# A change to a kernel

A Trainium2 kernel in raw Bass for eight cores. Each change is traced through the code before it is run; then its result is given, and at the end why.

## The inputs

From the reference program:

~~~python
D_MODEL = 1024
BATCH = 8
SEQ = 2048
DEPTH = 1
DEC_BATCH = 16
DEC_SEQ = 2048
MIX_WIDTH = D_MODEL
RET_WIDTH = MIX_WIDTH // 2
SSM_WIDTH = MIX_WIDTH - RET_WIDTH
RET_HEADS = 4
RET_HEAD_DIM = RET_WIDTH // RET_HEADS
RET_CHUNK = 128
ROPE_BASE = 10000.0
SSM_GROUP = 16
SSM_GROUPS = SSM_WIDTH // SSM_GROUP
SSM_STATE = 64
DT_MIN = 1e-3
DT_MAX = 1e-1
D_FF = 2816
CONV_WIDTH = 3
EPS = 1e-6
IN_WIDTH = 4 * RET_WIDTH + SSM_WIDTH
def setup_inputs(seed: int = 0) -> dict:
    key = jax.random.key(seed)
    ks = jax.random.split(key, 24)
    f32 = jnp.float32
    nrm = lambda k, s, sc: jax.random.normal(k, s, f32) * sc
    n_idx = jnp.arange(SSM_STATE, dtype=f32)
    sdir = (DEPTH, 2, SSM_GROUPS)
    return {
        "x_prompt": jax.random.normal(ks[0], (BATCH, SEQ, D_MODEL), f32),
        "x_sample": jax.random.normal(ks[1], (DEC_BATCH, DEC_SEQ, D_MODEL), f32),
        "norm_mix": 1.0 + nrm(ks[2], (DEPTH, D_MODEL), 0.02),
        "w_in": nrm(ks[3], (DEPTH, D_MODEL, IN_WIDTH), D_MODEL ** -0.5),
        "ret_gn_gain": 1.0 + nrm(ks[4], (DEPTH, RET_WIDTH), 0.02),
        "s5_lambda_re": -0.5 + nrm(ks[5], sdir + (SSM_STATE,), 0.01),
        "s5_lambda_im": math.pi * n_idx + nrm(ks[6], sdir + (SSM_STATE,), 0.01),
        "s5_log_dt": jax.random.uniform(ks[7], sdir, f32, math.log(DT_MIN), math.log(DT_MAX)),
        "s5_B_re": nrm(ks[8], sdir + (SSM_STATE, SSM_GROUP), (2 * SSM_GROUP) ** -0.5),
        "s5_B_im": nrm(ks[9], sdir + (SSM_STATE, SSM_GROUP), (2 * SSM_GROUP) ** -0.5),
        "s5_C_re": nrm(ks[10], sdir + (SSM_GROUP, SSM_STATE), SSM_STATE ** -0.5),
        "s5_C_im": nrm(ks[11], sdir + (SSM_GROUP, SSM_STATE), SSM_STATE ** -0.5),
        "s5_D": nrm(ks[12], (DEPTH, SSM_WIDTH), 1.0),
        "s5_glu_w": nrm(ks[13], (DEPTH, SSM_WIDTH, SSM_WIDTH), SSM_WIDTH ** -0.5),
        "s5_glu_b": nrm(ks[14], (DEPTH, SSM_WIDTH), 0.01),
        "w_out": nrm(ks[15], (DEPTH, MIX_WIDTH, D_MODEL), MIX_WIDTH ** -0.5),
        "norm_ffn": 1.0 + nrm(ks[16], (DEPTH, D_MODEL), 0.02),
        "w_up": nrm(ks[17], (DEPTH, D_MODEL, 2 * D_FF), D_MODEL ** -0.5),
        "conv_w": nrm(ks[18], (DEPTH, CONV_WIDTH, 2 * D_FF), CONV_WIDTH ** -0.5),
        "conv_b": nrm(ks[19], (DEPTH, 2 * D_FF), 0.01),
        "w_down": nrm(ks[20], (DEPTH, D_FF, D_MODEL), D_FF ** -0.5),
        "norm_final": 1.0 + nrm(ks[21], (D_MODEL,), 0.02),
    }
~~~

## The kernel

This version passes the check below. Parts that the changes do not touch are left out, as marked.

~~~python
import math
import contextlib
import numpy as np
import concourse.bass as bass
import concourse.mybir as mybir
from concourse.alu_op_type import AluOpType as ALU
from concourse.bass_utils import run_bass_kernel_spmd
F32 = mybir.dt.float32
BF16 = mybir.dt.bfloat16
AF = mybir.ActivationFunctionType
EPS = 1e-6
L = 2048
# ... lines 13 to 20 left out
TWO_PI = 2.0 * math.pi
MAGIC = 12582912.0
SIN_SCALE = 6.283185
# ... lines 24 to 66 left out
        self.top = 0
        self.hw = 0
    def alloc(self, nbytes, dt=BF16, pattern=None, **kw):
        nbytes = (nbytes + 63) // 64 * 64
        off = self.top
        self.top += nbytes
        self.hw = max(self.hw, self.top)
        assert self.top <= self.cap, ("SBUF overflow", self.top, self.cap)
        ap = self.big[:, off // 2:(off + nbytes) // 2]
        if dt is F32:
            ap = ap.bitcast(F32)
        if pattern is not None:
            ap = ap.rearrange(pattern, **kw)
        return ap
def emit(nc, counts):
    def din(name, shape, dt=F32):
        return nc.dram_tensor(name, list(shape), dt, kind="ExternalInput").ap()
# ... lines 84 to 112 left out
    s5sum = nc.dram_tensor("s5sum_s", [128, 16384], BF16).ap()
    s5far = nc.dram_tensor("s5far_s", [128, 16384], BF16).ap()
    CAP = 207 * 1024 + 512
    with contextlib.ExitStack() as st:
        big = st.enter_context(nc.sbuf_tensor("big", [128, CAP // 2], BF16))
        ph = [st.enter_context(nc.psum_tensor("ph%d" % i, [128, 1024], F32)) for i in range(4)]
        M = Mem(big, CAP)
# ... lines 120 to 123 left out
        def pbb(i):
            return pbf(i).bitcast(BF16)
        H0, H1 = slice(0, 64), slice(64, 128)
        ident = M.alloc(256)
# ... lines 128 to 130 left out
        COS = M.alloc(4096)
        SINS = M.alloc(4096)
        Dm = M.alloc(4 * 384 * 4, F32, "p (h n) -> p h n", h=4)
        XI = M.alloc(4096, F32, "p (h n) -> p h n", h=4)
        ZFB = M.alloc(64, F32)
# ... lines 136 to 143 left out
        MBASE = M.top
        def at(kb, nbytes, dt=BF16, pattern=None, **kw):
            M.top = MBASE + int(kb * 1024)
            return M.alloc(nbytes, dt, pattern, **kw)
        CE, CLSC, CMH = 0, 1, 2
        cvals = {CE: EPS, CLSC: LNSC, CMH: -0.5}
        for h in range(4):
            cvals[4 + h] = LN_G[h]
# ... lines 152 to 167 stand in the diff
        cA = M.alloc(8 * 128, F32, "p (q g) -> p q g", q=8)
# ... lines 169 to 195 stand in the diff
        Sx = at(48, 32768, F32, "p (r g a b) -> p r g a b", r=2, g=32, a=8)
        Sxj = at(48, 32768, F32, "p (r g j) -> p r g j", r=2, g=32)
        Sxm = at(48, 32768, F32, "p (m j) -> p m j", m=64)
        UJ = at(48, 16384, BF16, "p (k g m) -> p k g m", k=2, g=32)
        scA = at(80, 4096, F32, "p (r g b) -> p r g b", r=2, g=32)
        scB = at(84, 4096, F32, "p (r g b) -> p r g b", r=2, g=32)
        hT = at(88, 32768, BF16, "p (k t) -> p k t", k=8)
        NX = 4
        AHEAD, AHEAD_HB = 4, 2
        xt = [at(132.5 + 4 * i, 4096, F32) for i in range(NX)]
        hbs = [at(152.5 + 2 * i, 2048) for i in range(2)]
        nmixb = at(156.5, 4096, F32)
        junk = at(160.5, 2048)
# ... lines 209 to 211 left out
        M.top = MBASE + 120 * 1024
# ... lines 213 to 227 left out
        on = [M.alloc(2048, F32) for _ in range(2)]
# ... lines 229 to 246 left out
        M.top = MBASE + 160 * 1024 + 512
        acc = [[M.alloc(WIN * 4, F32) for vg in range(2)] for sl in range(NACC)]
        M.top = MBASE + 170 * 1024 + 512
        yo = [M.alloc(4096, F32) for _ in range(2)]
        junk3 = M.alloc(2048)
        c_cst, c_pool, c_et = sig("c_cst"), sig("c_pool"), sig("c_et")
        c_dve, c_act = sig("c_dve"), sig("c_act")
        p_sT, p_tap, a_sT, a_far, a_tap = sig("p_sT"), sig("p_tap"), sig("a_sT"), sig("a_far"), sig("a_tap")
        l_small = {n: sig("l_" + n, 16) for n in (
            "gain", "glub", "cw", "cb", "lr", "li", "dt", "br", "bi", "cr", "ci", "drep")}
        cv_v, cv_u, cv_h = sig("cv_v", 16), sig("cv_u", 16), [sig("cv_h%d" % h, 16) for h in range(4)]
        cv_o, cv_up, cv_dn, cv_g = sig("cv_o", 16), sig("cv_up", 16), sig("cv_dn", 16), sig("cv_g", 16)
        st_sum, st_far, st_tap = [sig("st_sum%d" % i, 16) for i in range(2)], [sig("st_far%d" % i, 16) for i in range(2)], sig("st_tap", 16)
        l_nm, l_xt = sig("l_nm", 16), [sig("l_xt%d" % i, 16) for i in range(NX)]
        g_eps = sig("g_eps")
        a_ss, g_rs, v_hb, p_tr, a_hT, v_hT = sig("a_ss"), sig("g_rs"), sig("v_hb"), sig("p_tr"), sig("a_hT"), sig("v_hT")
# ... lines 263 to 282 left out
        def unit_q(which, h):
            return (which * 4 + h) * 2048
        def unit_g(h):
            return 16384 + h * 1024
        def wI_unit(off, ncols):
            return wI[:, off:off + 8 * ncols].rearrange("p (k c) -> p k c", k=8)
        def w_in_cols(c0, ncols):
            return w_in_d.rearrange("(k p) c -> p k c", p=128)[:, :, c0:c0 + ncols]
# ... lines 291 to 293 left out
        def sp_program(sync):
            for n, dst, src in (("lr", sm["lr"], lre2_d), ("li", sm["li"], lim2_d), ("dt", sm["dt"], ldt2_d),
                                ("br", Braw_r.rearrange("p g c -> p (g c)"), bre2_d),
                                ("bi", Braw_i.rearrange("p g c -> p (g c)"), bim2_d),
                                ("cr", Cr_.rearrange("p g c -> p (g c)"), cre2_d),
                                ("ci", Ci_.rearrange("p g c -> p (g c)"), cim2_d),
                                ("drep", drep[:, 0:32], drep_d),
# ... lines 301 to 312 stand in the diff
                sp_heads(sync, s)
                sp_s5out(sync, s)
                sp_outproj(sync, s)
                sp_ffn(sync, s)
            sync.wait_ge(*st_y[0][NSEQ - 1, 14])
            sync.wait_ge(*st_y[1][NSEQ - 1, 15])
        def sp_norm_ahead(sync, s):
# ... lines 320 to 329 left out
            sync.dma_start(out=wv, in_=wI_unit(UNIT_V, 512)).then_inc(*l_wv(s))
# ... lines 331 to 333 left out
        def sp_norm(sync, s):
            for i in range(NX if s == 0 else NX + 2, 16):
                load_x(sync, s, i)
                if i == NX + 3:
                    if s > 0:
                        sync.wait_ge(*v_yo[s - 1, 15])
                        sync.wait_ge(*st_y[0][s - 1, 14])
# ... lines 341 to 346 stand in the diff
                        sync.dma_start(out=s5taps[t * 16:(t + 1) * 16, :].rearrange("c (g m) -> c g m", g=32), in_=taps[0:16, :, (7 - t) * 16:(7 - t) * 16 + 384]).then_inc(*st_tap(t))
            load_head(sync, s, 0, "g")
            load_head(sync, s, 0, "k")
            load_head(sync, s, 0, "q")
            sync.wait_ge(*p_v[s, 15])
            for i in range(2):
                sync.dma_start(out=WSm[i].rearrange("p g r k m -> p (g r k m)"), in_=s5sum[:, i * 8192:(i + 1) * 8192]).then_inc(*l_ws[i](s))
# ... lines 354 to 359 stand in the diff
                sync.dma_start(out=wg, in_=wI_unit(unit_g(h), 128)).then_inc(*l_wg(s, h))
            elif part == "k":
                if h > 0:
                    sync.wait_ge(*p_grp[s, h - 1, 11])
                sync.dma_start(out=wq[1], in_=wI_unit(unit_q(1, h), 256)).then_inc(*l_wq[1](s, h))
            else:
                if h > 0:
                    sync.wait_ge(*p_grp[s, h - 1, 19])
                sync.dma_start(out=wq[0], in_=wI_unit(unit_q(0, h), 256)).then_inc(*l_wq[0](s, h))
# ... lines 369 to 447 left out
        def pool_program(gpsimd):
            for k, v in cvals.items():
                gpsimd.memset(cst[:, k:k + 1], float(v)).then_inc(*c_cst(k))
            gpsimd.memset(identf, 0.0).then_inc(*c_pool("id0"))
            gpsimd.wait_ge(*c_pool["id0"])
            gpsimd.affine_select(out=identf, in_=identf, pattern=[[-1, 128]], compare_op=ALU.not_equal, fill=1.0, base=0,
                                 channel_multiplier=1).then_inc(*c_pool("identf"))
            gpsimd.memset(onesm, 1.0 / 128.0).then_inc(*c_pool("onesm"))
            gpsimd.iota(out=pidx[:, 0:1], pattern=[[0, 1]], base=0, channel_multiplier=1, allow_small_or_imprecise_dtypes=True).then_inc(*c_pool("pidx"))
            gpsimd.iota(out=lidx, pattern=[[1, 2048]], base=0, channel_multiplier=0, allow_small_or_imprecise_dtypes=True).then_inc(*c_pool("lidx"))
            gpsimd.iota(out=nd, pattern=[[1, 384]], base=-128, channel_multiplier=-1, allow_small_or_imprecise_dtypes=True).then_inc(*c_pool("nd"))
# ... lines 459 to 492 stand in the diff
            gpsimd.wait_ge(g_eps.sem, g_eps.n)
            gpsimd.tensor_tensor(out=stat[:, a + 1, i:i + 1], in0=stat[:, a, i:i + 1], in1=cst[:, CMH:CMH + 1], op=ALU.pow).then_inc(*done)
        def convert_wup(gpsimd, cp, vg):
# ... lines 496 to 520 left out
        def pool_across(gpsimd, s, m, o):
# ... lines 522 to 532 left out
            elif o == 2:
                gpsimd.wait_ge(*g_scan[s, m, 1])
                gpsimd.tensor_tensor(out=dst, in0=dst, in1=t0, op=ALU.add).then_inc(*g_scan(s, m, 2))
            else:
                gpsimd.wait_ge(*g_scan[s, m, 2])
                gpsimd.tensor_tensor(out=dst, in0=dst, in1=t1, op=ALU.add).then_inc(*g_scan(s, m, 3))
        def pool_rot(gpsimd, s, h, n):
# ... lines 540 to 548 left out
            gpsimd.tensor_tensor(out=dst[:, tsl], in0=r1[rr], in1=r2[rr], op=ALU.add).then_inc(*g_rot(s, h, which, ui))
# ... lines 550 to 556 left out
        def pool_glu(gpsimd, s):
            for n in range(1, 16, 2):
                tb, ct = divmod(n, 4)
# ... lines 560 to 562 left out
        def pool_ffn(gpsimd, s):
            for gi, grp in enumerate(GROUPS):
# ... lines 565 to 568 left out
                for k, (c, w) in enumerate((c, w) for c in range(NCT) for w in grp):
# ... lines 570 to 573 left out
                    inst = gpsimd.tensor_tensor(out=aT[:, c, a % RING:a % RING + cut - a], in0=gate[:, 0:cut - a], in1=val[:, 0:cut - a], op=ALU.mult)
                    if cut < b:
                        inst = gpsimd.tensor_tensor(out=aT[:, c, 0:b - cut], in0=gate[:, cut - a:b - a], in1=val[:, cut - a:b - a], op=ALU.mult)
# ... lines 577 to 591 left out
        def act_setup(scalar):
            scalar.wait_ge(*c_dve["imod"])
            scalar.activation(out=invf[:, 0:1], in_=imod[:, 0:1], func=AF.Exp, scale=-math.log(10000.0) / 64.0).then_inc(*c_act("invf"))
            scalar.wait_ge(*l_small["dt"][0])
            scalar.activation(out=sm["dt"], in_=sm["dt"], func=AF.Exp).then_inc(*c_act("dt"))
            scalar.wait_ge(*c_pool["nidx"])
            scalar.wait_ge(*c_cst[19])
            scalar.activation(out=nd, in_=nd, func=AF.Abs).then_inc(*c_act("nd"))
            scalar.wait_ge(*c_act["nd"])
            for h in range(4):
                scalar.activation(out=Dm[:, h, :], in_=nd, func=AF.Exp, scale=LN_G[h], bias=cst[:, CLSC:CLSC + 1]).then_inc(*c_act("Dm", h))
                scalar.activation(out=XI[:, h, :], in_=nidx, func=AF.Exp, scale=LN_G[h], bias=cst[:, 4 + h:5 + h]).then_inc(*c_act("XI", h))
                for a in range(2):
# ... lines 605 to 619 stand in the diff
                    if q >= 2 and r == 0:
                        scalar.wait_ge(*st_far[q % 2][q - 2])
                    scalar.activation(out=stgC[q % 2][:, r, :], in_=FC[q % 2][:, r, :], func=AF.Copy).then_inc(*a_far(q, r))
                for gl in range(8):
# ... lines 624 to 629 stand in the diff
                scalar.wait_ge(*a_ss[s, i - 1])
            elif s > 0:
# ... lines 632 to 639 stand in the diff
                    scalar.wait_ge(*p_tr[s, t])
                    scalar.activation(out=hT[:, :, t * 128:(t + 1) * 128], in_=pbb(t % 2).rearrange("p (k t) -> p k t", k=8), func=AF.Copy).then_inc(*a_hT(s, t))
                if i >= 3 and i % 2 == 1:
                    t = i - 3
                    scalar.wait_ge(*p_v[s, t])
                    scalar.activation(out=V[:, t, :], in_=pbf(2 + t % 2), func=AF.Copy).then_inc(*a_V(s, t))
        def act_u(scalar, s):
            if s == 0:
                scalar.wait_ge(*st_tap[7])
            for t in range(0, 16, 2):
                scalar.wait_ge(*p_u[s, t])
                scalar.activation(out=UJ[:, t // 8, :, (t % 8) * 16:(t % 8 + 1) * 16], in_=pbf(4 + t % 4).rearrange("p (g c) -> p g c", g=32), func=AF.Copy).then_inc(*a_UJ(s, t))
# ... lines 652 to 657 left out
            for b in range(16):
                scalar.wait_ge(*p_sum[s, b])
                scalar.activation(out=Sxj[H0, :, b * 2:b * 2 + 2, :].rearrange("p r g j -> p g r j"), in_=pbf(4 + b % 4)[H0, :].rearrange("p (g r j) -> p g r j", g=2, r=2), func=AF.Copy).then_inc(*a_Sx(s, b))
        def act_ub(scalar, s, m):
            kh, g8 = divmod(m, 4)
            scalar.wait_ge(*p_tru[s, m, 0])
            scalar.activation(out=Ub[:, kh, g8 * 8:g8 * 8 + 4, :].rearrange("p g j -> p (g j)"), in_=pbf(m % 2 * 2), func=AF.Copy).then_inc(*a_Ub(s, m))
# ... lines 665 to 674 left out
        def act_ret(scalar, s, h, n):
            if n == 0:
                scalar.wait_ge(*p_trk[s, h, n])
                src = pbb(6).rearrange("p (j a d) -> p j a d", j=4, a=2)
                for d, K in enumerate((Kf, Kb)):
                    for a in range(2):
                        scalar.activation(out=K[:, a:8:2, :], in_=src[:, :, a, :], func=AF.Copy,
                                          scale=ZFB[:, h * 4 + d * 2 + a:h * 4 + d * 2 + a + 1]).then_inc(*a_K(s, h, d, a))
            if 2 <= n < 9:
                r = n - 2
                scalar.wait_ge(*v_R[s, h, r])
                scalar.activation(out=Rbf[:, r, :, :].rearrange("p a e -> p (a e)"), in_=R32[r % 2], func=AF.Copy).then_inc(*a_Rbf(s, h, r))
# ... lines 687 to 692 left out
            if n in (13, 15, 17, 19):
# ... lines 694 to 699 left out
                scalar.activation(out=sd, in_=sd, func=AF.Exp, scale=-0.5).then_inc(*a_ors(s, h, b4))
        def act_fs(scalar, s, m):
# ... lines 702 to 707 left out
            scalar.activation(out=Fs[half][H0, rows, 16:128], in_=Sxm[H0, src, 0:112], func=AF.Copy).then_inc(*a_Fs(s, m, 0))
            scalar.activation(out=Fs[half][H0, rows, 1:16], in_=Sxm[H0, src, 112:127], func=AF.Copy).then_inc(*a_Fs(s, m))
        def dve_fs(vector, s, m):
# ... lines 711 to 717 left out
            vector.tensor_copy(out=Fs[half][H1, rows, 112:127], in_=Sxm[H1, src, 126:111:-1]).then_inc(*v_Fs(s, m, 1))
            if m % 2 == 1:
                vector.memset(Fs[half][H0, :, 0:1], 0.0).then_inc(*v_fz(s, half, 0))
                vector.memset(Fs[half][H1, :, 127:128], 0.0).then_inc(*v_fz(s, half, 1))
        def act_s5out(scalar, s):
            for ct in range(5):
                for m in range(4):
                    if ct < 4 and m % 2 == 0:
                        n = ct * 4 + m
                        scalar.wait_ge(*p_y[s, n])
                        scalar.activation(out=YJ[:, :, n * 32:(n + 1) * 32].rearrange("p t (g c) -> p g t c", g=2),
                                          in_=pbf(n % 4).rearrange("p (g t c) -> p g t c", g=2, t=16), func=AF.Copy).then_inc(*a_YJ(s, n))
# ... lines 730 to 740 left out
        def act_outproj(scalar, s):
            for i in range(18):
                if i < 16:
# ... lines 744 to 746 left out
                    scalar.activation(out=junk2, in_=x1[i % 3], func=AF.Square, scale=1.0 / 32.0, accum_out=stat[:, 2, i:i + 1]).then_inc(*a_ss2(s, i))
                if i >= 2:
                    t = i - 2
                    scalar.wait_ge(*p_tr2[s, t])
                    scalar.activation(out=h2T[:, :, t * 128:(t + 1) * 128], in_=pbb(4 + t % 2).rearrange("p (k t) -> p k t", k=8), func=AF.Copy).then_inc(*a_h2T(s, t))
        def act_ffn(scalar, s):
# ... lines 753 to 762 left out
            def squares(gi):
                for i in TILES[gi]:
# ... lines 765 to 767 left out
                    scalar.activation(out=junk3, in_=x1[i % 3], func=AF.Square, scale=1.0 / 32.0, accum_out=stat[:, 4, i:i + 1]).then_inc(*a_ss3(s, i))
            for gi, grp in enumerate(GROUPS):
                for k, (c, w) in enumerate((c, w) for c in range(NCT) for w in grp):
                    a, b = WINDOWS[w]
                    off = 1 if a > 0 else 0
                    for vg in range(2):
# ... lines 774 to 777 left out
                        scalar.activation(out=acc[slot_of(gi, k)][vg][:, 0:b - a], in_=pbf((k % 2) * 2 + vg)[:, off:off + b - a], func=AF.Identity,
                                          scale=cw[:, ch, 1:2], bias=cb[:, ch:ch + 1]).then_inc(*a_z(s, w, c, vg))
# ... lines 780 to 782 left out
                        squares(gi - 1)
                gelu(gi, NCT * len(grp) - 1)
            if s + 1 < NSEQ:
                for i in range(AHEAD):
# ... lines 787 to 793 stand in the diff
                dve_norm(vector, s)
                dve_u(vector, s)
                dve_heads(vector, s)
                dve_s5out(vector, s)
                dve_outproj(vector, s)
                dve_ffn(vector, s)
        def chained(vector, inst, *key):
# ... lines 801 to 807 stand in the diff
            chained(vector, ops.tensor_copy(out=identc.rearrange("p (a b) -> p a b", a=8), in_=identf.rearrange("p (b a) -> p a b", a=8)), "identc")
# ... lines 809 to 830 stand in the diff
                chained(vector, ops.tensor_tensor(out=out, in0=in0, in1=in1, op=op), *key)
            def ts(out, in_, scalar, op):
                chained(vector, ops.tensor_single_scalar(out=out, in_=in_, scalar=scalar, op=op))
            def stt(out, in0, scalar, in1, op0, op1):
                chained(vector, ops.scalar_tensor_tensor(out=out, in0=in0, scalar=scalar, in1=in1, op0=op0, op1=op1))
# ... lines 836 to 840 left out
            vector.wait_ge(*c_act["dt"])
            tt(t0, lr, dt, ALU.mult)
            chained(vector, ops.tensor_scalar(out=t0, in0=t0, scalar1=-8.0, scalar2=1.0 / 16.0, op0=ALU.max, op1=ALU.mult))
# ... lines 844 to 902 left out
        def dve_s5_weights(vector):
            ops = vector
            def tt(out, in0, in1, op, *key):
                chained(vector, ops.tensor_tensor(out=out, in0=in0, in1=in1, op=op), *key)
# ... lines 907 to 910 left out
            def bX(ap, q):
                return ap[:, q * 8:(q + 1) * 8, :].unsqueeze(2).to_broadcast([128, 8, 16, 16])
            def bE(ap, q):
                return ap[:, q * 8:(q + 1) * 8, :].unsqueeze(3).to_broadcast([128, 8, 16, 16])
            for n in ("br", "bi", "cr", "ci", "drep"):
                vector.wait_ge(*l_small[n][0])
            tt(BBr, Braw_r, bc_g(sm["CR"]), ALU.mult)
            tt(BBi, Braw_i, bc_g(sm["CI"]), ALU.mult)
            tt(BBr, BBr, BBi, ALU.subtract)
            tt(BBi, Braw_i, bc_g(sm["CR"]), ALU.mult)
            tt(Braw_r, Braw_r, bc_g(sm["CI"]), ALU.mult)
            tt(BBi, BBi, Braw_r, ALU.add)
            for d, H, other in ((0, H0, H1), (1, H1, H0)):
                chained(vector, ops.memset(BDr[d][other, :, :], 0.0))
                chained(vector, ops.memset(BDi[d][other, :, :], 0.0))
                chained(vector, ops.tensor_copy(out=BDr[d][H, :, :], in_=BBr[H, :, :]))
                chained(vector, ops.tensor_copy(out=BDi[d][H, :, :], in_=BBi[H, :, :]))
# ... lines 928 to 945 stand in the diff
                tt(p0, bX(Cr_, q), bE(EC[0], q), ALU.mult)
                tt(p1, bX(Ci_, q), bE(EC[1], q), ALU.mult)
                if q >= 2:
                    vector.wait_ge(*p_tap[q * 8 - 9])
                    vector.wait_ge(*a_far[q - 2, 1])
                tt(out[:, 0, :], prod[0], prod[1], ALU.subtract, "C", q, 0)
# ... lines 952 to 958 stand in the diff
            vector.wait_ge(*g_rs[s, i])
            if i >= 2:
# ... lines 961 to 968 stand in the diff
                    vector.tensor_copy(out=hT[:, :, (i - 1) * 128:i * 128], in_=pbb((i - 1) % 2).rearrange("p (k t) -> p k t", k=8)).then_inc(*v_hT(s, i - 1))
                if 0 <= i - 2 < 16 and (i - 2) % 2 == 1:
                    vector.wait_ge(*p_v[s, i - 2])
                    vector.tensor_copy(out=V[:, i - 2, :], in_=pbf(2 + (i - 2) % 2)).then_inc(*v_V(s, i - 2))
        def dve_u(vector, s):
# ... lines 974 to 984 left out
            for b in range(16):
                vector.wait_ge(*p_sum[s, b])
                vector.tensor_copy(out=Sxj[H1, :, b * 2:b * 2 + 2, ::-1].rearrange("p r g j -> p g r j"), in_=pbf(4 + b % 4)[H1, :].rearrange("p (g r j) -> p g r j", g=2, r=2)).then_inc(*v_Sx(s, b))
        def dve_ub(vector, s, m):
            kh, g8 = divmod(m, 4)
            vector.wait_ge(*p_tru[s, m, 1])
            vector.tensor_copy(out=Ub[:, kh, g8 * 8 + 4:g8 * 8 + 8, :].rearrange("p g j -> p (g j)"), in_=pbf(m % 2 * 2 + 1)).then_inc(*v_Ub(s, m))
        def dve_heads(vector, s):
            vector.wait_ge(*a_Sx[s, 15])
# ... lines 994 to 999 stand in the diff
                    if hh < 4 and n >= 4:
                        dve_rot(vector, s, hh, n)
                    if hh > 0:
# ... lines 1003 to 1008 left out
        def dve_rot(vector, s, h, n):
            tb, part = divmod((n - 4) % 8, 2)
# ... lines 1011 to 1017 left out
            vector.tensor_tensor(out=dst[ui % 2], in0=pbf((h * 20 + n) % 4), in1=table[:, tb * 512:(tb + 1) * 512], op=ALU.mult).then_inc(*v_r(s, h, n))
        def dve_ret(vector, s, h, n):
# ... lines 1020 to 1026 left out
            if 2 <= n < 9:
# ... lines 1028 to 1035 left out
                else:
                    vector.wait_ge(*v_R[s, h, r - 1])
                    vector.scalar_tensor_tensor(out=R32[r % 2], in0=R32[(r - 1) % 2], scalar=G256[h], in1=pbf(4 + r % 2)[:, 0:256], op0=ALU.mult, op1=ALU.add).then_inc(*v_R(s, h, r))
            if 2 <= n < 10:
# ... lines 1040 to 1043 left out
                for a in range(2):
                    inst = vector.tensor_tensor(out=Sm[:, c, a, :], in0=pbf(6 + c % 2)[:, a * 256:(a + 1) * 256], in1=Dm[:, h, 128 - 128 * a:384 - 128 * a], op=ALU.mult)
# ... lines 1046 to 1076 left out
        def dve_s5out(vector, s):
# ... lines 1078 to 1081 left out
            for n in range(0, 16, 2):
                tb, ct = divmod(n, 4)
# ... lines 1084 to 1086 left out
        def dve_outproj(vector, s):
            for i in range(17):
                if i < 16:
# ... lines 1090 to 1092 left out
                    for hf in range(2):
# ... lines 1094 to 1096 left out
                        vector.tensor_tensor(out=x1[i % 3][:, hsl], in0=pbf(b * 2 + hf), in1=xt2[b][:, hsl], op=ALU.add).then_inc(*v_x1(s, i, hf))
# ... lines 1098 to 1105 left out
        def dve_ffn(vector, s):
            if s == 0:
                vector.wait_ge(*l_small["cw"][0])
            def finish(gi):
                if gi == 0:
                    vector.wait_ge(*l_nfb[s])
                for i in TILES[gi]:
                    vector.wait_ge(*p_dn[s, i])
                    vector.wait_ge(*l_x1[i % 3][s, i])
                    for hf in range(2):
                        hsl = slice(hf * 512, (hf + 1) * 512)
                        inst = vector.tensor_tensor(out=x1[i % 3][:, hsl], in0=pbf(4 + (i % 2) * 2 + hf), in1=x1[i % 3][:, hsl], op=ALU.add)
# ... lines 1118 to 1122 left out
            for gi, grp in enumerate(GROUPS):
                for k, (c, w) in enumerate((c, w) for c in range(NCT) for w in grp):
# ... lines 1125 to 1129 left out
                    for vg in range(2):
                        A_ = acc[slot_of(gi, k)][vg]
                        vector.wait_ge(*a_z[s, w, c, vg])
                        vector.scalar_tensor_tensor(out=A_[:, lo:n], in0=pbf((k % 2) * 2 + vg)[:, off + lo - 1:off + n - 1], scalar=cw[:, vg * NCT + c, 0:1],
                                                    in1=A_[:, lo:n], op0=ALU.mult, op1=ALU.add).then_inc(*v_c1(s, w, c, vg))
                    for vg in range(2):
                        A_ = acc[slot_of(gi, k)][vg]
                        vector.wait_ge(*v_c1[s, w, c, vg])
                        vector.scalar_tensor_tensor(out=A_[:, 0:hi_], in0=pbf((k % 2) * 2 + vg)[:, off + 1:off + 1 + hi_], scalar=cw[:, vg * NCT + c, 2:3],
                                                    in1=A_[:, 0:hi_], op0=ALU.mult, op1=ALU.add).then_inc(*v_c2(s, w, c, vg))
                    if k == 1 and gi > 0:
                        finish(gi - 1)
            if s + 1 < NSEQ:
                for i in range(AHEAD_HB):
                    dve_hb(vector, s + 1, i)
            finish(len(GROUPS) - 1)
        def pe_program(tensor):
            pe_setup(tensor)
            for s in range(NSEQ):
                pe_norm(tensor, s)
                pe_u(tensor, s)
                pe_heads(tensor, s)
                pe_s5out(tensor, s)
# ... lines 1153 to 1168 stand in the diff
                if gl == 0:
                    tensor.wait_ge(*c_dve["C", q, 1])
                if g >= 4:
                    tensor.wait_ge(*a_tap[g - 4])
                out = pbf(4 + g % 4)[0:16, :]
                for (d, e0, o0) in ((1, 1, 0), (0, 0, 256)):
                    csl = slice(gl * 256 + e0 * 16, gl * 256 + (e0 + 15) * 16)
                    tensor.matmul(out[:, o0:o0 + 240], lhsT=BDr[d][:, g, :], rhs=FC[q % 2][:, 0, csl], start=True, stop=False)
                    tensor.matmul(out[:, o0:o0 + 240], lhsT=BDi[d][:, g, :], rhs=FC[q % 2][:, 1, csl], start=False, stop=True)
# ... lines 1178 to 1189 stand in the diff
                    if i >= 2:
                        tensor.wait_ge(*done_by(a_hT, v_hT, i)[s, i - 2])
                    for kt in range(8):
                        inst = tensor.transpose(out=pbb(i % 2)[:, kt * 128:(kt + 1) * 128], in_=hbs[i % 2][:, kt * 128:(kt + 1) * 128], identity=ident)
                    inst.then_inc(*p_tr(s, i))
# ... lines 1195 to 1200 stand in the diff
                        tensor.wait_ge(*done_by(a_V, v_V, t)[s, t - 2])
                    for kt in range(8):
                        inst = tensor.matmul(pbf(2 + t % 2), lhsT=hT[:, kt, t * 128:(t + 1) * 128], rhs=wv[:, kt, :], start=kt == 0, stop=kt == 7)
                    inst.then_inc(*p_v(s, t))
        def pe_u(tensor, s):
# ... lines 1206 to 1208 left out
            def transposes(m):
                kh, g8 = divmod(m, 4)
# ... lines 1211 to 1222 left out
                for gg in range(8):
                    inst = tensor.matmul(pbf(m % 2 * 2 + gg // 4)[:, gg % 4 * 128:(gg % 4 + 1) * 128], lhsT=UJ[:, kh, g8 * 8 + gg, :], rhs=identc, start=True, stop=True)
                    if gg % 4 == 3:
                        inst.then_inc(*p_tru(s, m, gg // 4))
# ... lines 1227 to 1238 left out
            for b in range(16):
# ... lines 1240 to 1244 left out
                for m in range(4):
                    gg, r = divmod(m, 2)
# ... lines 1247 to 1259 left out
        def pe_group(tensor, s, h, n):
# ... lines 1261 to 1269 left out
            for kt in range(8):
                if n < 4:
                    w, tb = wg[:, kt, :], n
                else:
                    tb, part = divmod((n - 4) % 8, 2)
# ... lines 1275 to 1345 left out
        def pe_s5out(tensor, s):
# ... lines 1347 to 1383 left out
            for n in range(16):
                tb, ct = divmod(n, 4)
# ... lines 1386 to 1459 left out
def _prep_weights(inp):
# ... lines 1461 to 1488 left out
    drep = np.ascontiguousarray(np.tile(dsk.reshape(32, 16).T, (8, 1)))
# ... lines 1490 to 1526 left out
~~~

## The check

Each version is built for the chip and then run in the instruction-level simulator with its race detector on. The run must end, and the outputs must be finite and agree with the reference within bounds. A version can fail by a data race, a semaphore race, a deadlock, NaN or inf, wrong values, a read of memory that it has not written, or a refusal by the build. The simulator fills memory that was never written with NaN and refuses most reads of bytes that still belong to an earlier tile.

## Change 1, to the kernel above

~~~diff
--- before.py
+++ after.py
@@ -152,16 +152,28 @@
             cvals[8 + h] = 255.0 * LN_G[h] + LNSC
             cvals[12 + h] = 127.0 * LN_G[h] + LNSC
             cvals[16 + h] = 128.0 * LN_G[h] + LNSC
-        M.top = MBASE
-        taps = M.alloc(32 * 496 * 2, BF16, "p (g m) -> p g m", g=32)
+        taps = at(0, 32 * 496 * 2, BF16, "p (g m) -> p g m", g=32)
+        stgC = [at(32 + 8 * i, 8192, BF16, "p (r m) -> p r m", r=2) for i in range(2)]
+        FB = [at(48 + 8 * i, 8192, BF16, "p (r m) -> p r m", r=2) for i in range(2)]
+        prod = [at(64 + 8 * i, 8192, F32) for i in range(2)]
+        EB = [at(80 + 2 * i, 2048, F32, "p (g t) -> p g t", g=32) for i in range(2)]
+        Braw_r, Braw_i = [at(84 + 2 * i, 2048, F32, "p (g c) -> p g c", g=32) for i in range(2)]
+        M.top = MBASE + 88 * 1024
+        BBr = M.alloc(2048, F32, "p (g c) -> p g c", g=32)
+        BBi = M.alloc(2048, F32, "p (g c) -> p g c", g=32)
+        BDr = [M.alloc(2048, F32, "p (g c) -> p g c", g=32) for _ in range(2)]
+        BDi = [M.alloc(2048, F32, "p (g c) -> p g c", g=32) for _ in range(2)]
+        Cr_ = M.alloc(2048, F32, "p (g c) -> p g c", g=32)
+        Ci_ = M.alloc(2048, F32, "p (g c) -> p g c", g=32)
+        Cn_ = M.alloc(2048, F32, "p (g c) -> p g c", g=32)
+        diagD = M.alloc(2048, F32, "p (g c) -> p g c", g=32)
         identf = M.alloc(512, F32)
         pidx = M.alloc(64, F32)
         hi = M.alloc(64, F32)
         imod = M.alloc(64, F32)
         invf = M.alloc(64, F32)
         sgn = M.alloc(64, F32)
-        nd = M.alloc(384 * 4, F32)
-        nidx = M.alloc(1024, F32)
+        drep = M.alloc(128, F32)
         sm = {}
         for nm in ["lr", "li", "dt", "t0", "t1", "t2", "AR", "AI", "CR", "CI", "u0", "u1", "u2", "u3"]:
             sm[nm] = M.alloc(128, F32)
@@ -169,27 +181,16 @@
         cB = M.alloc(8 * 128, F32, "p (q g) -> p q g", q=8)
         PWr = M.alloc(17 * 128, F32, "p (q g) -> p q g", q=17)
         PWi = M.alloc(17 * 128, F32, "p (q g) -> p q g", q=17)
+        assert M.top <= MBASE + 120 * 1024
+        stgB = [at(kb, 8192) for kb in (120.5, 170.5)]
+        EC = [at(128.5 + 2 * i, 2048, F32, "p (g t) -> p g t", g=32) for i in range(2)]
+        FC = [at(132.5 + 16 * i, 16384, F32, "p (r m) -> p r m", r=2) for i in range(2)]
+        M.top = MBASE + 165 * 1024
         MPi = M.alloc(9 * 128, F32, "p (q g) -> p q g", q=9)
-        EB = [M.alloc(2048, F32, "p (g t) -> p g t", g=32) for _ in range(2)]
-        EC = [M.alloc(2048, F32, "p (g t) -> p g t", g=32) for _ in range(2)]
-        Braw_r = M.alloc(2048, F32, "p (g c) -> p g c", g=32)
-        Braw_i = M.alloc(2048, F32, "p (g c) -> p g c", g=32)
-        BBr = M.alloc(2048, F32, "p (g c) -> p g c", g=32)
-        BBi = M.alloc(2048, F32, "p (g c) -> p g c", g=32)
-        BDr = [M.alloc(2048, F32, "p (g c) -> p g c", g=32) for _ in range(2)]
-        BDi = [M.alloc(2048, F32, "p (g c) -> p g c", g=32) for _ in range(2)]
-        Cr_ = M.alloc(2048, F32, "p (g c) -> p g c", g=32)
-        Ci_ = M.alloc(2048, F32, "p (g c) -> p g c", g=32)
-        Cn_ = M.alloc(2048, F32, "p (g c) -> p g c", g=32)
-        drep = M.alloc(128, F32)
-        diagD = M.alloc(2048, F32, "p (g c) -> p g c", g=32)
-        stgB = [M.alloc(8192) for _ in range(2)]
-        stgC = [M.alloc(8192, BF16, "p (r m) -> p r m", r=2) for _ in range(2)]
-        prod = [M.alloc(8192, F32) for _ in range(2)]
-        FB = [M.alloc(8192, BF16, "p (r m) -> p r m", r=2) for _ in range(2)]
-        FC = [M.alloc(16384, F32, "p (r m) -> p r m", r=2) for _ in range(2)]
-        lidx, ta, tb_, t2_ = (FC[0][:, 0, :], FC[0][:, 1, :], FC[1][:, 0, :], FC[1][:, 1, :])
-        t3_ = prod[0]
+        nd = M.alloc(384 * 4, F32)
+        nidx = M.alloc(1024, F32)
+        lidx, ta = stgB[0].bitcast(F32), stgB[1].bitcast(F32)
+        tb_, t2_ = (at(48 + 8 * i, 8192, F32) for i in range(2))
         mixT = at(0, 32768, BF16, "p (k t) -> p k t", k=8)
         Ub = at(16, 16384, BF16, "p (k g j) -> p k g j", k=2, g=32)
         V = at(32, 16384, BF16, "p (i c) -> p i c", i=16)
@@ -301,12 +302,10 @@
                                 ("gain", gain[:, 0:4], gain_d), ("glub", glub[:, 0:4], glub_d),
                                 ("cw", cw.rearrange("p c k -> p (c k)"), cw_d), ("cb", cb[:, 0:44], cb_d)):
                 sync.dma_start(out=dst, in_=src).then_inc(*l_small[n](0))
-            sync.wait_ge(*c_dve["last"])
+            sync.wait_ge(*c_dve["C", 3, 1])
             sync.wait_ge(*p_tap[31])
+            sync.wait_ge(*a_far[3, 1])
             sync.wait_ge(*a_tap[31])
-            for i in range(2):
-                sync.wait_ge(*st_sum[i][2 + i])
-                sync.wait_ge(*st_far[i][2 + i])
             sp_norm_ahead(sync, 0)
             for s in range(NSEQ):
                 sp_norm(sync, s)
@@ -341,6 +340,7 @@
                         sync.wait_ge(*st_y[1][s - 1, 15])
                     else:
                         sync.wait_ge(*cv_u[0])
+                        sync.wait_ge(*st_sum[1][3])
                     sync.dma_start(out=wu, in_=wI_unit(UNIT_U, 512)).then_inc(*l_wu(s))
                 if s == 0 and i == 12:
                     for t in range(8):
@@ -354,6 +354,8 @@
         def load_head(sync, s, h, part):
             if s == 0 and part == "g":
                 sync.wait_ge(*cv_h[h][2])
+                if h == 0:
+                    sync.wait_ge(*st_sum[0][2])
             if part == "g":
                 if h > 0:
                     sync.wait_ge(*p_grp[s, h - 1, 3])
@@ -459,34 +461,52 @@
             gpsimd.iota(out=nidx, pattern=[[1, 256]], base=0, channel_multiplier=0, allow_small_or_imprecise_dtypes=True).then_inc(*c_pool("nidx"))
             gpsimd.dma_start(out=wI_unit(UNIT_V, 512), in_=w_in_cols(2560, 512)).then_inc(*cv_v(0))
             gpsimd.dma_start(out=wI_unit(UNIT_U, 512), in_=w_in_cols(3072, 512)).then_inc(*cv_u(0))
-            for h in range(4):
-                gpsimd.dma_start(out=wI_unit(unit_g(h), 128), in_=w_in_cols(2048 + h * 128, 128)).then_inc(*cv_h[h](0))
-                gpsimd.dma_start(out=wI_unit(unit_q(1, h), 256), in_=w_in_cols(1024 + h * 256, 256)).then_inc(*cv_h[h](1))
-                gpsimd.dma_start(out=wI_unit(unit_q(0, h), 256), in_=w_in_cols(h * 256, 256)).then_inc(*cv_h[h](2))
+            convert_head(gpsimd, 0)
+            gpsimd.wait_ge(*c_act["invf"])
+            gpsimd.tensor_scalar(out=ta, in0=lidx, scalar1=invf[:, 0:1], scalar2=1.0 / TWO_PI, op0=ALU.mult, op1=ALU.mult).then_inc(*c_pool("ta"))
+            gpsimd.wait_ge(*c_pool["ta"])
+            gpsimd.tensor_single_scalar(out=tb_, in_=ta, scalar=0.25, op=ALU.add).then_inc(*c_pool("tb"))
+            for name, t in (("sin", ta), ("cos", tb_)):
+                gpsimd.wait_ge(*c_pool["tb"])
+                gpsimd.tensor_single_scalar(out=t2_ if name == "sin" else lidx, in_=t, scalar=MAGIC, op=ALU.add).then_inc(*c_pool(name, 0))
+                gpsimd.wait_ge(*c_pool[name, 0])
+                gpsimd.tensor_single_scalar(out=t2_ if name == "sin" else lidx, in_=t2_ if name == "sin" else lidx, scalar=MAGIC, op=ALU.subtract).then_inc(*c_pool(name, 1))
+                gpsimd.wait_ge(*c_pool[name, 1])
+                gpsimd.tensor_tensor(out=t, in0=t, in1=t2_ if name == "sin" else lidx, op=ALU.subtract).then_inc(*c_pool(name + "_arg"))
             gpsimd.wait_ge(*c_dve["pw"])
+            gpsimd.wait_ge(*c_pool["cos_arg"])
+            for ri, PW in enumerate((PWr, PWi)):
+                gpsimd.tensor_copy(out=EC[ri][H0, :, :], in_=PW[H0, 1:17, :].rearrange("p q g -> p g q")).then_inc(*c_et("C", ri, 0))
+                gpsimd.tensor_copy(out=EC[ri][H1, :, :], in_=PW[H1, 16:0:-1, :].rearrange("p q g -> p g q")).then_inc(*c_et("C", ri, 1))
             for ri, PW in enumerate((PWr, PWi)):
                 gpsimd.tensor_copy(out=EB[ri][H0, :, :], in_=PW[H0, 15::-1, :].rearrange("p q g -> p g q")).then_inc(*c_et("B", ri, 0))
                 gpsimd.tensor_copy(out=EB[ri][H1, :, :], in_=PW[H1, 0:16, :].rearrange("p q g -> p g q")).then_inc(*c_et("B", ri, 1))
-            for ri, PW in enumerate((PWr, PWi)):
-                gpsimd.tensor_copy(out=EC[ri][H0, :, :], in_=PW[H0, 1:17, :].rearrange("p q g -> p g q")).then_inc(*c_et("C", ri, 0))
-                gpsimd.tensor_copy(out=EC[ri][H1, :, :], in_=PW[H1, 16:0:-1, :].rearrange("p q g -> p g q")).then_inc(*c_et("C", ri, 1))
-            for q in range(4):
-                gpsimd.wait_ge(*a_sT[q, 3])
-                gpsimd.dma_start(out=s5sum[:, q * 4096:(q + 1) * 4096], in_=stgB[q % 2]).then_inc(*st_sum[q % 2](q))
+            for h in range(1, 4):
+                convert_head(gpsimd, h)
             gpsimd.dma_start(out=wO, in_=w_out_d).then_inc(*cv_o(0))
             gpsimd.dma_start(out=wG, in_=glu_w_d).then_inc(*cv_g(0))
             far_v = s5far.rearrange("p (r q m) -> p r q m", r=2, q=4)
             for q in range(4):
                 gpsimd.wait_ge(*a_far[q, 1])
                 gpsimd.dma_start(out=far_v[:, :, q, :], in_=stgC[q % 2]).then_inc(*st_far[q % 2](q))
+            for q in range(4):
+                if q == 3:
+                    for i in range(AHEAD):
+                        rstd(gpsimd, a_ss[0, i], g_rs(0, i), 0, i)
+                gpsimd.wait_ge(*a_sT[q, 3])
+                gpsimd.dma_start(out=s5sum[:, q * 4096:(q + 1) * 4096], in_=stgB[q % 2]).then_inc(*st_sum[q % 2](q))
             for s in range(NSEQ):
-                for i in range(AHEAD if s > 0 else 0, 16):
+                for i in range(AHEAD, 16):
                     rstd(gpsimd, a_ss[s, i], g_rs(s, i), 0, i)
                 pool_heads(gpsimd, s)
                 pool_glu(gpsimd, s)
                 for i in range(16):
                     rstd(gpsimd, a_ss2[s, i], g_rs2(s, i), 2, i)
                 pool_ffn(gpsimd, s)
+        def convert_head(gpsimd, h):
+            gpsimd.dma_start(out=wI_unit(unit_g(h), 128), in_=w_in_cols(2048 + h * 128, 128)).then_inc(*cv_h[h](0))
+            gpsimd.dma_start(out=wI_unit(unit_q(1, h), 256), in_=w_in_cols(1024 + h * 256, 256)).then_inc(*cv_h[h](1))
+            gpsimd.dma_start(out=wI_unit(unit_q(0, h), 256), in_=w_in_cols(h * 256, 256)).then_inc(*cv_h[h](2))
         def rstd(gpsimd, squares, done, a, i):
             gpsimd.wait_ge(*squares)
             gpsimd.tensor_single_scalar(out=stat[:, a, i:i + 1], in_=stat[:, a, i:i + 1], scalar=EPS, op=ALU.add).then_inc(*g_eps(a, g_eps.n))
@@ -605,15 +625,11 @@
                     fb, bb = (8 + h, CLSC) if a == 0 else (12 + h, 16 + h)
                     scalar.activation(out=ZFB[:, h * 4 + a:h * 4 + a + 1], in_=pidx[:, 0:1], func=AF.Exp, scale=-LN_G[h], bias=cst[:, fb:fb + 1]).then_inc(*c_act("ZF", h, a))
                     scalar.activation(out=ZFB[:, h * 4 + 2 + a:h * 4 + 3 + a], in_=pidx[:, 0:1], func=AF.Exp, scale=LN_G[h], bias=cst[:, bb:bb + 1]).then_inc(*c_act("ZB", h, a))
-            for k in ("sin", "cos"):
-                scalar.wait_ge(*c_dve[k + "_arg"])
-                scalar.activation(out=ta if k == "sin" else tb_, in_=ta if k == "sin" else tb_, func=AF.Sin, scale=SIN_SCALE).then_inc(*c_act(k))
-            for q in range(4):
-                for b in range(4):
-                    scalar.wait_ge(*p_sT[q, b])
-                    if q >= 2 and b == 0:
-                        scalar.wait_ge(*st_sum[q % 2][q - 2])
-                    scalar.activation(out=stgB[q % 2][:, b * 1024:(b + 1) * 1024], in_=pbb(b), func=AF.Copy).then_inc(*a_sT(q, b))
+            scalar.wait_ge(*c_pool["sin_arg"])
+            scalar.wait_ge(*c_dve["sgn"])
+            scalar.activation(out=SINS, in_=ta, func=AF.Sin, scale=sgn[:, 0:1]).then_inc(*c_act("sin"))
+            scalar.wait_ge(*c_pool["cos_arg"])
+            scalar.activation(out=COS, in_=tb_, func=AF.Sin, scale=SIN_SCALE).then_inc(*c_act("cos"))
             for q in range(4):
                 for r in range(2):
                     scalar.wait_ge(*c_dve["C", q, r])
@@ -624,6 +640,15 @@
                     g = q * 8 + gl
                     scalar.wait_ge(*p_tap[g])
                     scalar.activation(out=taps[0:16, g, :], in_=pbf(4 + g % 4)[0:16, 0:496], func=AF.Copy).then_inc(*a_tap(g))
+            for q in range(4):
+                if q == 3:
+                    for i in range(AHEAD):
+                        act_sq(scalar, 0, i)
+                for b in range(4):
+                    scalar.wait_ge(*p_sT[q, b])
+                    if q >= 2 and b == 0:
+                        scalar.wait_ge(*st_sum[q % 2][q - 2])
+                    scalar.activation(out=stgB[q % 2][:, b * 1024:(b + 1) * 1024], in_=pbb(b), func=AF.Copy).then_inc(*a_sT(q, b))
         def act_sq(scalar, s, i):
             scalar.wait_ge(*l_xt[i % NX][s, i])
             if i > 0:
@@ -632,8 +657,11 @@
                 scalar.wait_ge(*g_aT[s - 1, GROUPS[-1][-1], NCT - 1])
             scalar.activation(out=junk, in_=xt[i % NX], func=AF.Square, scale=1.0 / 32.0, accum_out=stat[:, 0, i:i + 1]).then_inc(*a_ss(s, i))
         def act_norm(scalar, s):
+            if s == 0:
+                for i in range(2):
+                    scalar.wait_ge(*st_far[i][2 + i])
             for i in range(18):
-                if (AHEAD if s > 0 else 0) <= i < 16:
+                if AHEAD <= i < 16:
                     act_sq(scalar, s, i)
                 if i >= 2 and i % 2 == 0:
                     t = i - 2
@@ -787,7 +815,7 @@
                     act_sq(scalar, s + 1, i)
             squares(len(GROUPS) - 1)
         def dve_program(vector):
-            dve_rope_tables(vector)
+            dve_identities(vector)
             dve_s5_tables(vector)
             dve_s5_weights(vector)
             for s in range(NSEQ):
@@ -801,7 +829,7 @@
             key = key or (c_dve.n,)
             inst.then_inc(*c_dve(*key))
             vector.wait_ge(c_dve.sem, c_dve.n)
-        def dve_rope_tables(vector):
+        def dve_identities(vector):
             ops = vector
             vector.wait_ge(*c_pool["nidx"])
             chained(vector, ops.tensor_copy(out=ident, in_=identf), "ident")
@@ -809,22 +837,7 @@
             chained(vector, ops.tensor_copy(out=identn.rearrange("p (b a) -> p b a", a=8), in_=identf.rearrange("p (a b) -> p b a", a=8)), "identn")
             chained(vector, ops.tensor_single_scalar(out=hi[:, 0:1], in_=pidx[:, 0:1], scalar=64.0, op=ALU.is_ge))
             chained(vector, ops.scalar_tensor_tensor(out=imod[:, 0:1], in0=hi[:, 0:1], scalar=-64.0, in1=pidx[:, 0:1], op0=ALU.mult, op1=ALU.add), "imod")
-            chained(vector, ops.tensor_scalar(out=sgn[:, 0:1], in0=hi[:, 0:1], scalar1=2.0, scalar2=-1.0, op0=ALU.mult, op1=ALU.add))
-            vector.wait_ge(*c_act["invf"])
-            chained(vector, ops.tensor_scalar(out=ta, in0=lidx, scalar1=invf[:, 0:1], scalar2=1.0 / TWO_PI, op0=ALU.mult, op1=ALU.mult))
-            chained(vector, ops.tensor_single_scalar(out=tb_, in_=ta, scalar=0.25, op=ALU.add))
-            chained(vector, ops.tensor_single_scalar(out=t2_, in_=ta, scalar=MAGIC, op=ALU.add))
-            chained(vector, ops.tensor_single_scalar(out=t2_, in_=t2_, scalar=MAGIC, op=ALU.subtract))
-            chained(vector, ops.tensor_tensor(out=ta, in0=ta, in1=t2_, op=ALU.subtract), "sin_arg")
-            chained(vector, ops.tensor_single_scalar(out=t3_, in_=tb_, scalar=MAGIC, op=ALU.add))
-            chained(vector, ops.tensor_single_scalar(out=t3_, in_=t3_, scalar=MAGIC, op=ALU.subtract))
-            chained(vector, ops.tensor_tensor(out=tb_, in0=tb_, in1=t3_, op=ALU.subtract), "cos_arg")
-        def dve_rope_last(vector):
-            ops = vector
-            vector.wait_ge(*c_act["sin"])
-            chained(vector, ops.tensor_scalar(out=SINS, in0=ta, scalar1=sgn[:, 0:1], scalar2=None, op0=ALU.mult))
-            vector.wait_ge(*c_act["cos"])
-            chained(vector, ops.tensor_copy(out=COS, in_=tb_), "rope")
+            chained(vector, ops.tensor_scalar(out=sgn[:, 0:1], in0=hi[:, 0:1], scalar1=2.0 * SIN_SCALE, scalar2=-SIN_SCALE, op0=ALU.mult, op1=ALU.add), "sgn")
         def dve_s5_tables(vector):
             ops = vector
             def tt(out, in0, in1, op, *key):
@@ -928,18 +941,6 @@
             chained(vector, ops.tensor_single_scalar(out=Cn_, in_=Ci_, scalar=-1.0, op=ALU.mult))
             tt(diagD[0:16, :, :], identf[0:16, 0:16].unsqueeze(1).to_broadcast([16, 32, 16]), drep[0:16, 0:32].unsqueeze(2).to_broadcast([16, 32, 16]), ALU.mult, "lag0")
             p0, p1 = v4(prod[0]), v4(prod[1])
-            vector.wait_ge(*c_et["B", 1, 1])
-            for q in range(4):
-                out = FB[q % 2]
-                tt(p0, bX(BBr, q), bE(EB[0], q), ALU.mult)
-                tt(p1, bX(BBi, q), bE(EB[1], q), ALU.mult)
-                if q >= 2:
-                    vector.wait_ge(*p_sT[q - 2, 3])
-                tt(out[:, 0, :], prod[0], prod[1], ALU.subtract)
-                tt(p0, bX(BBr, q), bE(EB[1], q), ALU.mult)
-                tt(p1, bX(BBi, q), bE(EB[0], q), ALU.mult)
-                tt(out[:, 1, :], prod[0], prod[1], ALU.add, "B", q)
-            dve_rope_last(vector)
             vector.wait_ge(*c_et["C", 1, 1])
             for q in range(4):
                 out = FC[q % 2]
@@ -952,7 +953,20 @@
                 tt(p0, bX(Cr_, q), bE(EC[1], q), ALU.mult)
                 tt(p1, bX(Ci_, q), bE(EC[0], q), ALU.mult)
                 chained(vector, ops.scalar_tensor_tensor(out=out[:, 1, :], in0=prod[0], scalar=-1.0, in1=prod[1], op0=ALU.mult, op1=ALU.subtract), "C", q, 1)
-            chained(vector, ops.memset(prod[0][:, 0:1], 0.0), "last")
+            vector.wait_ge(*c_et["B", 1, 1])
+            vector.wait_ge(*c_act["cos"])
+            for q in range(4):
+                out = FB[q % 2]
+                tt(p0, bX(BBr, q), bE(EB[0], q), ALU.mult)
+                tt(p1, bX(BBi, q), bE(EB[1], q), ALU.mult)
+                if q >= 2:
+                    vector.wait_ge(*p_sT[q - 2, 3])
+                tt(out[:, 0, :], prod[0], prod[1], ALU.subtract)
+                tt(p0, bX(BBr, q), bE(EB[1], q), ALU.mult)
+                tt(p1, bX(BBi, q), bE(EB[0], q), ALU.mult)
+                tt(out[:, 1, :], prod[0], prod[1], ALU.add, "B", q)
+            for i in range(AHEAD_HB):
+                dve_hb(vector, 0, i)
         def dve_hb(vector, s, i):
             if i == 0:
                 vector.wait_ge(*l_nm[s])
@@ -961,8 +975,11 @@
                 vector.wait_ge(*p_tr[s, i - 2])
             vector.scalar_tensor_tensor(out=hbs[i % 2], in0=xt[i % NX], scalar=stat[:, 1, i:i + 1], in1=nmixb, op0=ALU.mult, op1=ALU.mult).then_inc(*v_hb(s, i))
         def dve_norm(vector, s):
+            if s == 0:
+                for i in range(2):
+                    vector.wait_ge(*st_far[i][2 + i])
             for i in range(18):
-                if (AHEAD_HB if s > 0 else 0) <= i < 16:
+                if AHEAD_HB <= i < 16:
                     dve_hb(vector, s, i)
                 if 0 <= i - 1 < 16 and (i - 1) % 2 == 1:
                     vector.wait_ge(*p_tr[s, i - 1])
@@ -994,6 +1011,7 @@
             vector.wait_ge(*v_Sx[s, 15])
             if s == 0:
                 vector.wait_ge(*l_small["gain"][0])
+                vector.wait_ge(*c_act["cos"])
             m = 0
             for hh in range(5):
                 for n in range(20):
@@ -1153,16 +1171,6 @@
                 pe_outproj(tensor, s)
                 pe_ffn(tensor, s)
         def pe_setup(tensor):
-            for q in range(4):
-                tensor.wait_ge(*c_dve["B", q])
-                for b in range(4):
-                    if q > 0:
-                        tensor.wait_ge(*a_sT[q - 1, b])
-                    for m in range(8):
-                        gg, r, kh = m // 4, (m // 2) % 2, m % 2
-                        c0 = (b * 2 + gg) * 256 + kh * 128
-                        inst = tensor.transpose(out=pbb(b)[:, m * 128:(m + 1) * 128], in_=FB[q % 2][:, r, c0:c0 + 128], identity=ident)
-                    inst.then_inc(*p_sT(q, b))
             tensor.wait_ge(*c_dve["lag0"])
             for g in range(32):
                 q, gl = divmod(g, 8)
@@ -1178,12 +1186,22 @@
                 tensor.matmul(out[:, 240:256], lhsT=BBr[:, g, :], rhs=Cr_[:, g, :], start=True, stop=False)
                 tensor.matmul(out[:, 240:256], lhsT=BBi[:, g, :], rhs=Cn_[:, g, :], start=False, stop=False)
                 tensor.matmul(out[:, 240:256], lhsT=identf[0:16, 0:16], rhs=diagD[0:16, g, :], start=False, stop=True).then_inc(*p_tap(g))
+            for q in range(4):
+                tensor.wait_ge(*c_dve["B", q])
+                for b in range(4):
+                    if q > 0:
+                        tensor.wait_ge(*a_sT[q - 1, b])
+                    for m in range(8):
+                        gg, r, kh = m // 4, (m // 2) % 2, m % 2
+                        c0 = (b * 2 + gg) * 256 + kh * 128
+                        inst = tensor.transpose(out=pbb(b)[:, m * 128:(m + 1) * 128], in_=FB[q % 2][:, r, c0:c0 + 128], identity=ident)
+                    inst.then_inc(*p_sT(q, b))
         def pe_norm(tensor, s):
             if s > 0:
                 tensor.wait_ge(*v_c2[s - 1, GROUPS[-1][-1], NCT - 2, 1])
                 tensor.wait_ge(*v_c2[s - 1, GROUPS[-1][-1], NCT - 1, 1])
             else:
-                tensor.wait_ge(*a_sT[3, 3])
+                tensor.wait_ge(*a_sT[3, 1])
             for i in range(17):
                 if i < 16:
                     tensor.wait_ge(*v_hb[s, i])
@@ -1195,6 +1213,8 @@
                 if i > 0:
                     t = i - 1
                     if t == 0:
+                        if s == 0:
+                            tensor.wait_ge(*a_sT[3, 3])
                         tensor.wait_ge(*l_wv[s])
                     tensor.wait_ge(*done_by(a_hT, v_hT, t)[s, t])
                     if t >= 2:
~~~

### Trace

1. Hunks in order.
 - Layout: `taps` at 0, `stgC` 32/40, `FB` 48/56, `prod` 64/72, `EB` 80/82, `Braw` 84/86, small tiles from 88, `stgB` 120.5/170.5, `EC` 128.5, `FC` 132.5/148.5, `MPi`, `nd`, `nidx` from 165. `lidx`, `ta` alias `stgB`; `tb_`, `t2_` alias `FB`.
 - SP: start waits become `C,3,1`, `p_tap[31]`, `a_far[3,1]`, `a_tap[31]`. `wu` gains `st_sum[1][3]`, `wg` gains `st_sum[0][2]`.
 - Pool: rope range reduction moves here; EC before EB; far stores before sum stores; four `rstd` before sum store 3.
 - ACT: sin/cos write the tables directly; four `act_sq` inside setup; sT copies after taps; `act_norm` waits `st_far`.
 - DVE: rope removed, C before B, two `dve_hb` ahead, `st_far` waits, `cos` waits.
 - PE: taps before sT; `a_sT[3,1]` and `a_sT[3,3]` split.

2. Space. From 88 KiB, ten 2048-byte tiles reach 108 KiB. Then 512 + 5·64 + 128 + 14·128 + 2·1024 + 2·2176 = 9152 bytes, which ends near 116.94, so `assert M.top <= MBASE + 120 * 1024` holds. `stgB[0]` is 120.5–128.5, `EC` 128.5–132.5, `FC` 132.5–164.5. From 165, 1152 + 1536 + 1024 bytes end at 168.625, below 170.5. `stgB[1]` ends at 178.5, under the 180.5 that `junk3` already reaches. No live setup tiles overlap except the four named aliases.

3. Aliases, first `lidx`/`ta`. `stgB[0].bitcast(F32)` gives 2048 fp32 elements, matching the iota. Does Pool's read of `lidx` follow the iota's completion? It waits `c_act["invf"]`, which waits `c_dve["imod"]`, and DVE began with `c_pool["nidx"]`. That count lies above `lidx`'s on one counter, so the chain orders it. Each further Pool step waits on its predecessor: `ta`, `tb`, then `(name, 0)`, `(name, 1)`. The cos path overwrites `lidx` only after `tb`, which is beyond the `ta` read. ACT writes `stgB` after its own waits on `sin_arg` and `cos_arg`.

4. `tb_`/`t2_` under `FB`. DVE writes `FB[0]` after `vector.wait_ge(*c_act["cos"])`. The cos ACTIVATE is the last reader of `tb_`, and the sin before it waited for the last reader of `t2_`. Closed for both slots.

5. Sine. `sgn` is hi·2S − S, so ±6.283185; with |ta| ≤ 0.5 the argument stays within 3.1415925, below pi. Sine is odd, so the sign survives. The Trainium skill's ScalarE page allows a per-partition scale operand. ACT waits `c_dve["sgn"]`, and the bf16 tables hold 2048 columns. Pool touches no PSUM here, and the magic add/subtract stores fp32 between operations, so rounding occurs as before.

6. EC/EB and C loop. Pool copies EC after `c_dve["pw"]`; DVE waits `c_et["C",1,1]`, count 4, and later B, count 8. At q=2 DVE waits `p_tap[7]` and `a_far[0,1]`; ACT at q=2 waits `st_far[0][0]`, which Pool issues from `a_far[0,1]`. At q=3 these are `p_tap[15]`, `a_far[1,1]` and `st_far[1][1]`. No cycle, and Pool's far stores do precede its wait on `a_sT`.

7. Cycle around q=3 of the sT loop? ACT at q=2 waits `st_sum[0][0]`, which Pool issues after `a_sT[0,3]`. At q=3 ACT runs `act_sq(0..3)`, needing `l_xt`; SP issues those loads after C, taps and far work, all earlier on ACT. Pool has done stores 0–2 and waits for `a_ss`, which ACT supplies. ACT then needs `p_sT[3,0]` from PE and `st_sum[1][1]`, both already reachable. DVE's B,3 needs only `p_sT[1,3]`. The four loads that `sp_norm_ahead` must issue for s=0 are in left-out lines; `sp_norm` starts at NX=4, consistent with them.

8. Early loads over setup tiles. `xt` is 132.5–148.5, exactly part of `FC`; `hbs`, `nmixb` and `junk` lie in `FC[1]`. Readers of `FC` are the tap matmuls (`p_tap[31]`) and ACT far copies (`a_far[3,1]`); its writer is done at `C,3,1`. DVE writes `hbs` only after `g_rs`, reached through `a_ss` and `l_xt`, so it inherits these waits. The exact place of `wv` is left out. Lengths suggest 162.5–170.5, over `MPi`, `nd` and `nidx`, whose last users are earlier DVE and ACT work before the waited signals.

9. Removed waits on SP: `st_sum`, `st_far`, `last`. The region of `stgB[1]` matches the guarded `wu`, and `stgB[0]` the guarded head weights, with g loaded before k and q. The declarations of these weights are left out. `s5sum` is read after both `st_sum` waits and `p_v[s,15]`; counters are cumulative, so all four stores are covered. `V` at 32–48 overlays `stgC`; ACT and DVE both wait `st_far[0][2]` and `st_far[1][3]` before writing it. SP inherits the far completion through `p_v[s,15]`.

10. `hT` at 88–120 covers BBr, identf, the powers and more. Its first write needs `p_tr[0,0]`, hence `v_hb[0,0]`, hence the end of DVE's B loop; taps precede on PE. Pool's reads of PW precede DVE's `c_et` waits. `UJ` and `Sx` cover FB and prod only after norm, behind PE results issued after all sT transposes.

11. PSUM. sT uses banks 0–3, taps 4–7. PE norm writes bank 0 and then bank 1 after `a_sT[3,1]`; ACT may still read banks 2 and 3. The Trainium skill counts collisions per bank and quadrant, so these are apart. The first V matmul, bank 2 at t=0, waits `a_sT[3,3]`. Banks 4–7 are clear of taps since SP waited `a_tap[31]` before any `xt` load.

12. Does the wait for `wu` stall SP? At i=7 it needs `st_sum[1][3]`, from Pool after four `rstd` and `a_sT[3,3]`. None needs tiles beyond xt 3. Loads 4–7 need hb 0–3; hb 2 waits `p_tr[0,0]`, whose `a_sT[3,1]` is already on its way. Loops now start at AHEAD and AHEAD_HB for every s, so each signal is raised once per tile.

13. Weighing. No printed line leaves an access unordered or a wait unmet. The riskiest new access is FB written over `tb_`, closed by the wait on `c_act["cos"]`; next comes PE's early reuse of banks 0–3, closed by `a_sT[3,1]` and `a_sT[3,3]`. The residual risk is in left-out placements of weight tiles. The forecast is a pass.

Verdict before the run: it passes the check (chance of passing: 84 in 100).

### Result

The version passed the check. It also gave the right result on a Trainium2 chip.

## Why change 1 passed

A near version failed with a data race:

~~~text
RaceCondition: Serialization hazard (Pool instruction with Q7 core 4 reading SBUF partitions 64-79 then Pool instruction with Q7 core 0 reading SBUF partitions 64-79): the earlier instruction is Pool instruction #43 and engine Pool is only synchronized with Pool instructions through #42 when the current instruction issues; two Q7 cores both reading, or both writing, the same 16 SBUF partitions at the same time can corrupt data and hang the Pool engine (seen on trn2 hardware). Make the Pool engine wait for the earlier instruction's completion before it issues the current one.
Earlier instruction:
[cut]
~~~

From that version to this one:

~~~diff
--- before.py
+++ after.py
@@ -475,4 +475,5 @@
                 gpsimd.tensor_tensor(out=t, in0=t, in1=t2_ if name == "sin" else lidx, op=ALU.subtract).then_inc(*c_pool(name + "_arg"))
             gpsimd.wait_ge(*c_dve["pw"])
+            gpsimd.wait_ge(*c_pool["cos_arg"])
             for ri, PW in enumerate((PWr, PWi)):
                 gpsimd.tensor_copy(out=EC[ri][H0, :, :], in_=PW[H0, 1:17, :].rearrange("p q g -> p g q")).then_inc(*c_et("C", ri, 0))
~~~

The range reduction moved to Pool puts full-width instructions directly before the half-width copies `EC[ri][H0, :, :]` and `EC[ri][H1, :, :]`. An operand starting at partition 0 gives core 4 partitions 64-79. An operand starting at 64 gives those same partitions to core 0. The message supplies the rule: two Q7 cores reading the same 16 partitions at once can corrupt data and hang the engine, so Pool must wait for the earlier instruction's completion.

The line that keeps this right is `gpsimd.wait_ge(*c_pool["cos_arg"])`. `c_dve["pw"]` cannot stand in for it: no printed DVE wait ahead of `pw` depends on the end of the range reduction, and DVE's waits on `c_act["cos"]` come only after it.

The near version differs by that line alone and failed with core 4 reading 64-79, then core 0 reading 64-79, Pool being synchronized only through #42. The pair is likely the last cos `tensor_tensor` (`cos_arg`, #43) and the first `H1` copy. No data dependency links them, since one reads `tb_` and `lidx` and the other reads `PWr`. Within the copies themselves, an `H0` copy uses only partitions 0-63 and an `H1` copy only 64-127, so they do not share partitions.

The trace in hindsight. The forecast was right, but the trace missed the risk that the near version shows. Step 6 treated the EC copies only through `pw` and `c_et`; no step asked which Q7 core reads which partitions, or quoted Pool's own wait on `cos_arg`. Step 13 named `FB` over `tb_` as riskiest instead.

Step 3 is false in "Each further Pool step waits on its predecessor": the first cos step waits on `c_pool["tb"]`, not on the `sin_arg` instruction just before it. Both are full-width, so each core keeps its own partitions.

The other counts, 9152 bytes, 116.94 and 168.625 KiB among them, hold. Steps 7, 8, 9 and 12 leaned on left-out lines; the result leaves no reported fault there.

To carry over. When work is moved onto Pool next to copies that start at partition 64, map each operand's partitions to Q7 cores from its start, and check that Pool waits for the earlier full-width instruction even where no data passes between them.
